# A change to a kernel

A Trainium2 kernel in raw Bass. Each change is traced through the code before it is run; then its result is given, and at the end why.

## The inputs

From the reference program:

~~~python
D_MODEL = 1024
BATCH = 1
SEQ = 256
DEPTH = 2
DEC_BATCH = 8
DEC_SEQ = 8
PAST_LEN = 1024
PAGE_SIZE = 128
N_MIXERS = 2
N_GDN_LAYERS = (DEPTH + 1) // 2
N_NSA_LAYERS = DEPTH // 2
RMS_EPS = 1e-6
GDN_QK_HEADS = 8
GDN_V_HEADS = 16
GDN_DK = 128
GDN_DV = 128
GDN_QK_DIM = GDN_QK_HEADS * GDN_DK
GDN_V_DIM = GDN_V_HEADS * GDN_DV
GDN_CONV_CH = 2 * GDN_QK_DIM + GDN_V_DIM
GDN_CONV_W = 4
GDN_CHUNK = 64
GDN_PROJ = GDN_CONV_CH + GDN_V_DIM + 2 * GDN_V_HEADS
NSA_HEADS = 16
NSA_KV_GROUPS = 4
NSA_GROUP_SIZE = NSA_HEADS // NSA_KV_GROUPS
NSA_DH = 64
NSA_Q_DIM = NSA_HEADS * NSA_DH
NSA_KV_DIM = NSA_KV_GROUPS * NSA_DH
NSA_N_KV = 6
NSA_N_GATES = 3
NSA_PROJ = NSA_Q_DIM + NSA_N_KV * NSA_KV_DIM + NSA_N_GATES * NSA_HEADS
CMP_STRIDE = 16
CMP_LEN = 2 * CMP_STRIDE
CMP_HIDDEN = 256
SEL_BLOCK = 64
SEL_TOPN = 8
WINDOW = 512
NSA_Q_BLOCK = 64
NEG_INF = -1e30
FORCE_SCORE = 1e9
D_FF = 2816
FFN_CONV_W = 3
kernel_name = "hybrid_gdn_nsa_convffn_step"
~~~

The reference program's inputs, by name, type and shape:

~~~text
x_prompt: float32 [1, 256, 1024]
x_sample: float32 [8, 8, 1024]
cache_nsa_kv: float32 [1, 80, 128, 4, 4, 64]
cache_nsa_win: float32 [1, 8, 512, 2, 4, 64]
state_gdn_s: float32 [1, 8, 16, 128, 128]
state_gdn_conv: float32 [1, 8, 3, 4096]
state_ffn_conv: float32 [2, 8, 2, 2816]
page_table: int32 [8, 8]
gdn_norm: float32 [1, 1024]
gdn_w_in: float32 [1, 1024, 6176]
gdn_conv_w: float32 [1, 4, 4096]
gdn_a_log: float32 [1, 16]
gdn_dt_bias: float32 [1, 16]
gdn_out_norm: float32 [1, 128]
gdn_w_out: float32 [1, 2048, 1024]
nsa_norm: float32 [1, 1024]
nsa_w_in: float32 [1, 1024, 2608]
nsa_cmp_pe: float32 [1, 2, 32, 64]
nsa_cmp_w1: float32 [1, 2, 32, 64, 256]
nsa_cmp_w2: float32 [1, 2, 256, 64]
nsa_w_out: float32 [1, 1024, 1024]
ffn_norm: float32 [2, 1024]
ffn_w_up: float32 [2, 1024, 5632]
ffn_conv_w: float32 [2, 3, 2816]
ffn_w_down: float32 [2, 2816, 1024]
final_norm: float32 [1024]
~~~

## The kernel

This version passes the check below. Parts that the changes do not touch are left out, as marked.

~~~python
from contextlib import ExitStack
import numpy as np
import concourse.bass as bass
from concourse import mybir
ALU = mybir.AluOpType
ACT = mybir.ActivationFunctionType
F32 = mybir.dt.float32
F32R = mybir.dt.float32r
I32 = mybir.dt.int32
AX = mybir.AxisListType
P = 128
D = 1024
KD = D // P
TP, NB, TQ = 256, 8, 8
TS = NB * TQ
T = TP + TS
# ... lines 17 to 23 left out
FF = 2816
# ... lines 25 to 27 left out
HEADS, GROUPS, DH = 16, 4, 64
REP = HEADS // GROUPS
Q_DIM = HEADS * DH
# ... lines 31 to 39 left out
PCMP = PSUB - 1
# ... lines 41 to 45 left out
RING = 4
# ... lines 47 to 135 left out
        self.sem, self.order, self.at, self.first = sem, order, 0, len(order) if lag else 1 if loop else 0
        self.index = {name: n for n, name in enumerate(order)}
        assert len(self.index) == len(order)
    def step(self, name):
        assert self.order[self.at] == name, (name, self.order[self.at])
        self.at = (self.at + 1) % len(self.order)
        return 1
    def count(self, name, it=0):
        return it * len(self.order) + self.index[name] + 1 + self.first
    def all_before(self, it, extra=0):
        return it * len(self.order) + extra + self.first
# ... lines 147 to 164 left out
def build(nc, ins, outs, where, base_cols):
    ctx = ExitStack()
    with ctx:
        def sem(name):
            return ctx.enter_context(nc.semaphore(name))
        def steps(name, order, loop=False, lag=False):
            return Steps(sem(name), order, loop, lag)
# ... lines 172 to 176 left out
        psum = ctx.enter_context(nc.psum_tensor("psum", [P, 8, 512], F32))
# ... lines 178 to 248 left out
        for tb, rows in ((0, P), (1, P), (2, TS)):
# ... lines 250 to 268 left out
        S1 = dict(pe=steps("turned", [f"g{n}" for n in range(7)] + ["sum"] + [f"g{n}" for n in range(7, NTURN)]),
                  dve=steps("turned_copied_dve", ["g0", "g2", "half0", "quarter0", "tile0", "g4", "half1", "quarter1", "tile1",
                                                  "half2", "quarter2", "tile2", "g6", "inverse"] + [f"scaled{k}" for k in range(KD)]),
                  act=steps("turned_copied_act", ["g1", "square0", "g3", "square1", "g5", "square2", "root", "g7", "g8", "g9", "g10", "g11"]))
# ... lines 273 to 287 left out
            pe.matmul(psum[:, SUM_BANK, 0:T], ones, rinv, start=True, stop=True).then_inc(pe_steps.sem, pe_steps.step("sum"))
# ... lines 289 to 370 left out
                self.pe_steps = steps(f"{name}_summed", ["sum"])
# ... lines 372 to 398 left out
                pe.matmul(psum[:, SUM_BANK, 0:T], ones, rinv, start=True, stop=True).then_inc(self.pe_steps.sem, self.pe_steps.step("sum"))
            def act_root(self, act):
                act.wait_ge(self.pe_steps.sem, self.pe_steps.count("sum"))
# ... lines 402 to 437 left out
        def stream(sp, name, source, only=None):
# ... lines 439 to 494 left out
        def multiply_unit(pe, name, i, j, tile, high, low, kn, lanes=(0, 1), from_tile=None):
            w = UNITS[name][0] + j
            pe.wait_ge(lo_done, w + 4 * i + 1)
            lo, hi = ring_lo[w % RING], (hi_wide if "down" in name else hi_ring)[w % RING]
# ... lines 499 to 562 left out
        def pe_gdn_in(pe):
# ... lines 564 to 579 left out
            for half in range(2):
                for k in range(KD):
                    cols = slice(half * VH, (half + 1) * VH)
# ... lines 583 to 681 left out
        def dve_gates(dve):
# ... lines 683 to 722 left out
            turned = psum[:, 5, 0:3 * 4 * VH].rearrange("p (u c h) -> p u c h", u=3, c=4)
# ... lines 724 to 753 left out
        W3 = 3 * P
        kS = space.take(W3)
        qS = space.take(T)
        hd = []
# ... lines 758 to 765 left out
        ktok = space.take(3, P)
# ... lines 767 to 771 left out
        row_src = [hd[h]["rows"][32 * h:32 * h + VH] for h in range(2)]
        row_ones = [ones[32 * h:32 * h + VH, :] for h in range(2)]
        o_heads = qkv[:, 2 * QKH:, :]
        SMALL, LEVELS = 5, 7
        head_size = 320 + 3 * W3 + 3 * T + W3 + 2 * P + NB * P + 6 * P
        pair_of = lambda at, n: space.take(2, head_size, off=scratch + W3 + T)[:, :, at:at + n].rearrange("p h (c q j) -> p h c q j", q=4, j=32)
        at_blocks, bts_blocks = pair_of(T + W3, W3), pair_of(T + 2 * W3, W3)
        compact = [const("spare")[:, 192 * x:192 * (x + 1)] for x in range(4)]
# ... lines 780 to 786 stand in the diff
            dve=steps("core_dve", both(["bts", "d", "cd", "at1"]) + ["atc", "ya", "yb", "x0"] + both(["at2"])
# ... lines 788 to 795 stand in the diff
        w1 = space.take(2, 16, CHID, off=at)
# ... lines 797 to 800 left out
        TURNED = 2
        turned = [space.take(4 * P, off=at + x * 4 * P) for x in range(TURNED)]
        turned_low = [rounded(f"turned_low{x}", turned[x]) for x in range(TURNED)]
        at += TURNED * 4 * P
        turned_high = [rounded(f"turned_high{x}", space.take(4 * P, off=o)) for x, o in ((0, at), (1, where["spare"][0] + 768))]
# ... lines 806 to 818 left out
        cmp_out = [sem("compressed_keys_stored"), sem("compressed_values_stored")]
# ... lines 820 to 827 stand in the diff
# ... lines 828 to 830 left out
            def load_raw(g, v, x, taken=None):
                for n in range(2 * NPG):
                    page = sp.value_load(pages_sb[0:1, bass.ds(2 * NPG * g + NB * NPG * v + n, 1)], min_val=0, max_val=NPOOL - 1)
                    if n == 0 and taken is not None:
                        sp.wait_ge(C["pe"].sem, taken)
                    src = kv_sub[bass.ds(page, 1)].rearrange("o n s c -> (o n) s c")[:, 8 * x:8 * x + 8, v * KV_DIM:(v + 1) * KV_DIM]
                    sp.dma_start(raw[x][8 * n:8 * n + 8], src).then_inc(raw_in[x], 16)
            def store_pair(g, v):
                i = g + 4 * v
                for h in range(2):
# ... lines 841 to 847 stand in the diff
                    sp.dma_start(cv_dram[:, bass.ds(2 * g, 2), :], cv_stage).then_inc(cmp_out[1], 16)
            def next_raw(g, v, x, i):
                load_raw(g, v, x, taken=C["pe"].count(f"t{4 * x + 3}", i))
            def load_w1_values(m):
                sp.wait_ge(C["pe"].sem, C["pe"].count(f"u{m}", 3))
                rows = ins["nsa_cmp_w1"][0, 1].rearrange("s d h -> (s d) h").rearrange("(a c p) h -> c p a h", p=P, a=2)
                sp.dma_start(w1[:, 0].rearrange("p (a c) h -> p c a h", a=2)[:, m], rows[m]).then_inc(w1_values_in[m], 16)
            new = outs["gdn_s_sample"].rearrange("l b h k v -> (l h) k b v")
            first = outs["gdn_s_prompt"].rearrange("l b h k v -> (l b h) k v")
            for x in range(2):
                load_raw(0, 0, x)
            for v in range(2):
# ... lines 860 to 867 left out
# ... lines 868 to 874 stand in the diff
# ... lines 875 to 881 left out
        def pe_bias_columns(pe):
            pe.wait_ge(bias_act, 1)
            for t in range(2):
# ... lines 885 to 908 stand in the diff
                                 start=(m == 0 and half == 0 and part == "low_weights"), stop=(m == 7 and half == 1 and part == "low_rows"))
                if part == "low_rows" and half == 1:
                    if t == 1:
                        last.then_inc(C["pe"].sem, C["pe"].step(f"u{m}"))
                    elif m == 7:
# ... lines 914 to 921 stand in the diff
                        for e in range(2):
                            g = 2 * x + e
                            last = pe.matmul(psum[64 * e:64 * e + DH, T_BANK, x * NC2:(x + 1) * NC2], w2_cmp[:, t, :],
                                             cmp_hid[t][:, group_at(g):group_at(g) + NC2], start=(t == 0), stop=(t == 1))
            else:
                for g in range(GROUPS):
                    for t in range(2):
                        for b in range(2):
# ... lines 930 to 974 stand in the diff
                for n in range(lo, hi):
                    hidden_part(pe, i, v, n)
            pe.wait_ge(act_steps.sem, act_steps.count("q", i - 1))
            pe.wait_ge(dve_steps.sem, dve_steps.count("qkd1", i - 1))
            for rhs, b in ((kS, 0), (qS, 1)):
# ... lines 980 to 1005 stand in the diff
                    pe.wait_ge(dve_steps.sem, dve_steps.count(ready, i))
                    pe.matmul(psum[0:32, bank, 4 * P - 8:4 * P], compact[1 if name == "cp" else 3][:, 0:32], ident[:, 0:8], start=True, stop=True)
                    for h, c in blocks_of:
                        for q in range(4):
# ... lines 1010 to 1021 stand in the diff
                    pe.wait_ge(dve_steps.sem, dve_steps.count(f"Y{h}" if k == SMALL else f"x{k - 1}{h}", i))
# ... lines 1023 to 1029 stand in the diff
                        pe.wait_ge(dve_steps.sem, dve_steps.count(f"p{k}{h}", i))
                        for c0, n in chunk[:2]:
                            last = pe.matmul(psum[:, A_BANK[h], c0:c0 + n], d["Y"][:, c0:c0 + P], d["P"][:, c0:c0 + n], start=True, stop=True)
                        last.then_inc(pe_steps.sem, pe_steps.step(f"x{k}{h}"))
                for h in range(2):
# ... lines 1035 to 1038 left out
                    for c0, n in chunk[:2]:
# ... lines 1040 to 1047 stand in the diff
                for u in range(3):
                    last = pe.transpose(psum[:, A_BANK[h], u * P:(u + 1) * P], hd[h]["v"][:, u * P:(u + 1) * P], ident)
# ... lines 1050 to 1056 stand in the diff
                for b in range(4):
                    for x in range(2):
                        for e in range(2):
                            last = pe.matmul(psum[64 * x + 32 * e:64 * x + 32 * e + 32, B_BANK[h], 3 * P:4 * P], kqmask[:, e, b, x, :],
                                             hd[h]["S0"][:, 4 * e + b, :], start=(b == 0), stop=(b == 3))
                last.then_inc(pe_steps.sem, pe_steps.step(f"ks{h}"))
            for h in range(2):
                d = hd[h]
                pe.wait_ge(dve_steps.sem, dve_steps.count(f"rs{h}", i))
                pe.wait_ge(act_steps.sem, act_steps.count(f"r{h}", i))
# ... lines 1067 to 1073 stand in the diff
                pe.wait_ge(act_steps.sem, act_steps.count(f"qs{h}", i))
                pe.matmul(psum[:, B_BANK[h], 0:P], d["kdec"][:, 0, :], d["vn"][:, 0, :], start=True, stop=True).then_inc(pe_steps.sem, pe_steps.step(f"s1{h}"))
            turn_rows(pe, i, 7)
            for h in range(2):
# ... lines 1078 to 1089 stand in the diff
                pe.matmul(psum[:, B_BANK[h], 3 * P:4 * P], d["kdec"][:, 1, :], d["vn"][:, 1, :], start=True, stop=True).then_inc(pe_steps.sem, pe_steps.step(f"s2{h}"))
            for h in range(2):
                d, o = hd[h], psum[:, A_BANK[h], :]
                pe.matmul(o[:, 0:P], d["vn"][:, 0, :], d["qkd"][:, 0:P], start=True, stop=True)
                pe.matmul(o[:, P:TP], d["vn"][:, 1, :], d["qkd"][:, P:TP], start=True, stop=False)
# ... lines 1095 to 1101 stand in the diff
                pe.wait_ge(act_steps.sem, act_steps.count(f"o{h}", i))
                pe.wait_ge(dve_steps.sem, dve_steps.count(f"s2{h}", i))
                for x, b in ((0, A_BANK[h]), (1, B_BANK[h])):
# ... lines 1105 to 1114 stand in the diff
            act.wait_ge(bias_pe, 1)
            act.copy(bias_rows, psum[:, 6, 0:CHID]).then_inc(bias_act, 1)
            act.wait_ge(bias_pe, 2)
            act.copy(pe_bias, psum[:, 4, 0:4]).then_inc(bias_act, 1)
# ... lines 1119 to 1155 stand in the diff
                for u in range(3):
                    r = P if u < 2 else TS
                    last = act.activation(hd[h]["R"][0:r, u, :], psum[0:r, A_BANK[h], u * P:(u + 1) * P], ACT.Copy,
                                          scale=gtok[0:r, u, C_B, bass.ds(2 * i + h, 1)])
                last.then_inc(act_steps.sem, act_steps.step(f"r{h}"))
            for h in range(2):
# ... lines 1162 to 1169 stand in the diff
            act.wait_ge(S5["pool"].sem, S5["pool"].count("kmask", i))
            for x in ("k", "q"):
# ... lines 1172 to 1178 stand in the diff
            dve_steps, pe_steps, act_steps, pool_steps = S5["dve"], S5["pe"], S5["act"], S5["pool"]
            dve.sem_inc(dve_steps.sem, dve_steps.first - 4)
            for h in range(2):
                rows_of(dve, 0, h).then_inc(dve_steps.sem, 2)
            dve.memset(kS[:, T:W3], 0.0).then_inc(pads, 1)
            for h in hd:
                for name in ("v", "at", "bts", "Y"):
                    dve.memset(h[name][:, T:W3], 0.0).then_inc(pads, 1)
# ... lines 1187 to 1190 left out
            with dve.Fori(0, QKH) as i:
                for h in range(2):
                    dve.wait_ge(pe_steps.sem, pe_steps.count(f"rows{h}", i))
                    dve.tensor_tensor(hd[h]["bts"][:, 0:T], psum[:, B_BANK[h], 0:T], const("strict3"), ALU.mult).then_inc(dve_steps.sem, dve_steps.step(f"bts{h}"))
# ... lines 1195 to 1197 left out
                        last = dve.tensor_scalar(hd[h]["dec"][:, c0:c0 + n], psum[:, A_BANK[h], c0:c0 + n], col(P, u, C_G, i, h), 0.0,
                                                 ALU.subtract, ALU.min)
# ... lines 1200 to 1202 left out
                    dve.tensor_tensor(hd[h]["dec"], hd[h]["dec"], const("causal3"), ALU.mult).then_inc(dve_steps.sem, dve_steps.step(f"cd{h}"))
# ... lines 1204 to 1206 left out
                        dve.wait_ge(pe_steps.sem, pe_steps.count("gram", i))
# ... lines 1208 to 1258 left out
                        dve.tensor_tensor(pair(hd[h]["P"][:, 0:n]), pair(psum[:, A_BANK[h], 0:n]),
                                          const(f"level{k}").unsqueeze(1).to_broadcast([P, 2, P]), ALU.mult).then_inc(dve_steps.sem, dve_steps.step(f"p{k}{h}"))
# ... lines 1261 to 1279 left out
                for h in range(2):
                    dve.wait_ge(pe_steps.sem, pe_steps.count(f"ks1{h}", i))
                    dve.scalar_tensor_tensor(out=hd[h]["R"][:, 1, :], in0=psum[:, B_BANK[h], P:2 * P], scalar=col(P, 1, C_N, i, h),
                                                    in1=hd[h]["R"][:, 1, :], op0=ALU.mult, op1=ALU.add).then_inc(dve_steps.sem, dve_steps.step(f"r1{h}"))
                for h in range(2):
                    dve.wait_ge(pe_steps.sem, pe_steps.count(f"v1{h}", i))
                    dve.tensor_copy(hd[h]["vn"][:, 1, :], psum[:, B_BANK[h], 2 * P:3 * P]).then_inc(dve_steps.sem, dve_steps.step(f"vn1{h}"))
                for h in range(2):
# ... lines 1288 to 1290 left out
                    dve.scalar_tensor_tensor(out=hd[h]["S"][:, 1, :], in0=hd[h]["S"][:, 0, :], scalar=hd[h]["egc"][:, TP - 1:TP],
                                                    in1=psum[:, B_BANK[h], 3 * P:4 * P], op0=ALU.mult, op1=ALU.add).then_inc(dve_steps.sem, dve_steps.step(f"s2{h}"))
# ... lines 1293 to 1295 left out
                for h in range(2):
                    dve.wait_ge(pe_steps.sem, pe_steps.count(f"snew{h}", i))
                    dve.wait_ge(pool_steps.sem, pool_steps.count(f"s0g{h}", i))
# ... lines 1299 to 1310 stand in the diff
        def split_w1(pool, v, m):
            part = lambda ap: ap.rearrange("p (a c) h -> p c a h", a=2)[:, m]
            if v:
                pool.wait_ge(w1_values_in[m], 16)
# ... lines 1315 to 1331 stand in the diff
                last = pool.tensor_tensor(kqmask[:, :, :, x, :], four.unsqueeze(1).to_broadcast([P, 2, 4, 32]),
                                          src[:, TP:T].rearrange("p (e c) -> p e c", e=2).unsqueeze(2).to_broadcast([P, 2, 4, 32]), ALU.mult)
            last.then_inc(pool_steps.sem, pool_steps.step("kmask"))
            pool.wait_ge(state_out, STATES * i + 16)
# ... lines 1336 to 1351 stand in the diff
        SPREAD_BANKS = (4, 5, 6, 7)
        S6 = dict(pe=steps("gate_norm_pe", [f"sum{g}" for g in range(8)] + [f"wide{j}" for j in range(VH)]),
                  act=steps("gate_norm_act", [f"sq{g}" for g in range(8)] + ["root"]),
# ... lines 1355 to 1357 left out
        def act_gate_norm(act):
            for g in range(8):
                if g >= 2:
                    act.wait_ge(S6["pe"].sem, S6["pe"].count(f"sum{g - 2}"))
# ... lines 1362 to 1416 left out
        def ffn_stage(l, norm, next_norm):
# ... lines 1418 to 1426 left out
            rows = space.take(FF, parts=18, off=dead)
# ... lines 1428 to 1446 left out
            def pe(eng):
                def unit(i, j, from_tile=None):
                    multiply_unit(eng, up, i, j, tile, h_high, lambda k: low_rounded[:, k, :], KD, from_tile=from_tile)
                def turn_tail(i, j, done):
# ... lines 1451 to 1453 left out
                    ins_ = eng.transpose(psum[0:nt, 4, j * P:(j + 1) * P], tails[:, j, 0:nt], ident)
# ... lines 1455 to 1568 left out
        def nsa_stages():
# ... lines 1570 to 1607 left out
            def stream_in(sp):
                w0 = UNITS["nsa_in"][0]
                w = ins["nsa_w_in"][0].rearrange("(k p) n -> p k n", p=P)
                for n in range(10):
                    sp.wait_ge(unit_done, w0 + n - RING + 1)
                    sl = slot(w0 + n)[:, 0:KD * 256]
                    if n < 4:
                        c0 = (n // 2) * 512 + (n % 2) * P
                        views = [(sl.rearrange("p (k r h d) -> p k r h d", k=KD, r=2, h=2)[:, :, r, h, :],
                                  w[:, :, c0 + 256 * h + DH * r:c0 + 256 * h + DH * (r + 1)]) for h in range(2) for r in range(2)]
                    else:
                        c0 = Q_DIM + (n - 4) * 256
# ... lines 1620 to 1875 left out
            X_BANK, T_BANK_K, Y_BANK, Z_BANK, P_BANK = (0, 1, 2), 3, 4, 5, (6, 7)
# ... lines 1877 to 2174 left out
                dve.wait_ge(a.sem, a.count("is", it))
# ... lines 2176 to 2370 left out
            def copy(eng, kind):
                for n in range(6):
                    if n % 2 == (kind == "dve"):
                        dst, src = y[:, n // 2, 512 * (n % 2):512 * (n % 2) + 512], psum[:, Y_BANK[n], :]
                        scale = inv_rows[:, n // 2:n // 2 + 1]
                        ins_ = eng.tensor_scalar(dst, src, scale, None, ALU.mult) if kind == "dve" else eng.activation(dst, src, ACT.Copy, scale=scale)
                        ins_.then_inc(s[kind].sem, s[kind].step(f"g{n}"))
# ... lines 2378 to 2594 left out
def kernel(**inputs):
# ... lines 2596 to 2607 left out
    outs = {name: nc.dram_tensor(f"out_{name}_dram", shape, _mybir.dt.float32, kind="ExternalOutput").ap()
# ... lines 2609 to 2612 left out
~~~

## The check

Each version is built for the chip and then run in the instruction-level simulator with its race detector on. The run must end, and the outputs must be finite and agree with the reference within bounds. A version can fail by a data race, a semaphore race, a deadlock, NaN or inf, wrong values, a read of memory that it has not written, or a refusal by the build. The simulator fills memory that was never written with NaN and refuses most reads of bytes that still belong to an earlier tile. The race detector takes semaphore waits and drains, with what follows from them, as order. Queue order serves between TensorE's matmuls and transposes, except in the row-tile case below; on another engine it does not order a compute instruction's write after an earlier compute instruction's read, whatever the distance. It also counts as data races, when nothing orders them, two engines on one PSUM bank and 32-partition quadrant, reads included; two matmuls from different row tiles of one tiling mode into one bank and quadrant; and two Pool instructions in which different Q7 cores both read or both write the same 16 partitions, the cores being counted from each operand's start partition. A wait on an engine's compute instruction covers its earlier compute instructions. Most reads of SBUF or PSUM bytes last written under another tensor's name are refused, padding included.

## Change 1, to the kernel above

~~~diff
--- before.py
+++ after.py
@@ -780,7 +780,7 @@
         at_c, X_c, Y_c, P_c = (x.rearrange("p (h c j) -> p h c j", h=2, c=3) for x in compact)
         both = lambda names: [f"{x}{h}" for x in names for h in range(2)]
         S5 = dict(
-            pe=steps("core_pe", ["gram0", "ktok", "gram"] + both(["rows"])
+            pe=steps("core_pe", ["gram0", "gram"] + both(["rows"]) + ["ktok"]
                      + [f"{x}{k}" for k in range(1, SMALL) for x in ("cp", "cx")]
                      + [f"{x}{k}{h}" for k in range(SMALL, LEVELS) for x in "pxy" for h in range(2) if not (x == "x" and k == LEVELS - 1)]
                      + both(["vtok", "ks", "v0", "s1", "ks1", "v1", "s2", "o"]) + both(["snew"]), lag=True),
@@ -788,8 +788,8 @@
                       + ["cp1"] + both(["qkd"]) + ["cx1", "cy1"] + both(["qd"]) + [f"{x}{k}" for k in range(2, SMALL) for x in ("cp", "cx", "cy")]
                       + both(["X", "Y"]) + [f"{x}{k}{h}" for k in range(SMALL, LEVELS) for x in "pxy" for h in range(2) if not (x == "x" and k == LEVELS - 1)]
                       + both(["rs", "vn0", "vns", "s1", "r1", "vn1", "s2", "row"]) + both(["snew"]), lag=True),
-            act=steps("core_act", both(["v"]) + ["ktok"] + both(["egc", "dec", "kdec", "r"]) + both(["qs"]) + both(["o"]) + ["k", "q"], lag=True),
-            pool=steps("core_pool", ["lo0", "lo1", "kmask"] + [f"lo{m}" for m in range(2, 7)] + ["s0g0", "s0g1", "lo7", "spread0", "spread1"], lag=True))
+            act=steps("core_act", both(["egc", "dec"]) + ["ktok"] + both(["v", "kdec", "r"]) + both(["qs"]) + both(["o"]) + ["k", "q"], lag=True),
+            pool=steps("core_pool", ["lo1", "kmask"] + [f"lo{m}" for m in range(2, 7)] + ["s0g0", "s0g1", "lo7", "spread0", "spread1", "lo0next"], lag=True))
         NC2 = 2 * NCMP
         UNITS_CMP = NB
         at = idle_at
@@ -820,8 +820,18 @@
         raw_in = [sem("raw_first_half_in"), sem("raw_second_half_in")]
         bias_pe, bias_act = sem("pe_bias_product"), sem("pe_bias_copied")
         C = dict(
-            pe=steps("cmp_pe", ["t0", "t1", "u0"] + [x for m in range(2, 8) for x in (f"t{m}", f"u{m - 1}")] + ["h0", "u7", "o"], lag=True),
-            act=steps("cmp_act", [f"{x}{m}" for m in range(8) for x in "cr"] + ["h0", "h1", "s"], loop=True))
+            pe=steps("cmp_pe", ["t1", "u0", "o_prev", "t2", "u1"] + [x for m in range(3, 8) for x in (f"t{m}", f"u{m - 1}")] + ["t0next", "h0", "u7"], lag=True),
+            act=steps("cmp_act", ["c1", "r1", "s_prev"] + [f"{x}{m}" for m in range(2, 8) for x in "cr"] + ["c0next", "r0next", "h0", "h1"], lag=True))
+        def c_count(eng, name, u):
+            if name in ("t0", "c0", "r0"):
+                if isinstance(u, int) and u == 0:
+                    return C[eng].first - (name == "c0")
+                return C[eng].count(f"{name}next", u - 1)
+            if name in ("o", "s"):
+                return C[eng].count(f"{name}_prev", u + 1)
+            return C[eng].count(name, u)
+        def low_rows_count(m, u):
+            return S5["pool"].count("lo0next", u - 1) if m == 0 else S5["pool"].count(f"lo{m}", u)
         H_BANK, T_BANK = (5, 6), 7
         def sp_compress(sp):
             sp.wait_ge(ab_done, 1)
@@ -841,7 +851,7 @@
                     sp.wait_ge(S5["dve"].sem, S5["dve"].count(f"snew{h}", i))
                     sp.dma_start(new[bass.ds(2 * i + h, 1)].rearrange("o k b v -> (o k) b v"), hd[h]["S0"]).then_inc(state_out, 16)
                     sp.dma_start(first[bass.ds(2 * i + h, 1)].rearrange("o k v -> (o k) v"), hd[h]["S"][:, 1, :]).then_inc(state_out, 16)
-                sp.wait_ge(C["act"].sem, C["act"].count("s", i))
+                sp.wait_ge(C["act"].sem, c_count("act", "s", i))
                 if v == 0:
                     sp.dma_start(ck_dram[:, :, bass.ds(NC2 * g, NC2)], ck_stage).then_inc(cmp_out[0], 16)
                 else:
@@ -868,7 +878,7 @@
                 store_pair(3, v)
                 if v == 0:
                     next_raw(0, 1, 1, 3)
-            sp.wait_ge(C["pe"].sem, C["pe"].count("o", UNITS_CMP - 1))
+            sp.wait_ge(C["pe"].sem, c_count("pe", "o", UNITS_CMP - 1))
         bias_rows = const("spare")[:, 768:768 + CHID]
         def pe_bias_products(pe):
             pe.wait_ge(w1_in, 48)
@@ -885,24 +895,32 @@
                 for odd in range(2):
                     last = pe.matmul(psum[:, 4, t:4:2], bias_rows[:, t * P:(t + 1) * P], ident[:, 32 * odd:32 * odd + 65:64], start=(odd == 0), stop=(odd == 1))
             last.then_inc(bias_pe, 1)
-        def turn_rows(pe, u, m):
+        def turn_rows(pe, u, m, first=False):
             if m % 4 == 0:
                 pe.wait_ge(raw_in[m // 4], 256 * (u + 1))
-            pe.wait_ge(C["act"].sem, C["act"].count(f"c{m - 1}", u) if m else C["act"].all_before(u))
+            if m == 0:
+                if not first:
+                    pe.wait_ge(C["act"].sem, c_count("act", "c7", u - 1))
+            elif m == 2 and not first:
+                pe.wait_ge(C["act"].sem, c_count("act", "s", u - 1))
+            else:
+                pe.wait_ge(C["act"].sem, c_count("act", f"c{m - 1}", u))
             for j in range(4):
                 c0 = (j % 2) * P
                 last = pe.transpose(psum[:, T_BANK, j * P:(j + 1) * P], raw[m // 4][:, 2 * (m % 4) + j // 2, c0:c0 + P], ident)
-            last.then_inc(C["pe"].sem, C["pe"].step(f"t{m}"))
+            last.then_inc(C["pe"].sem, C["pe"].step(f"t{m}" if m else "t0next") if m or not first else 1)
         HIGH_FIRST = ([(t, half, part) for t in range(2) for half in range(2) for part in ("low_weights", "high_weights")]
                       + [(t, half, "low_rows") for t in range(2) for half in range(2)])
         def hidden_part(pe, u, v, n):
             m, piece = n // 4, n % 4
             if piece == 0:
                 pe.wait_ge(w1_split, 8 * v + m + 1)
-                pe.wait_ge(C["act"].sem, C["act"].count(f"r{m}", u))
+                pe.wait_ge(C["act"].sem, c_count("act", f"r{m}", u))
+                if m == 0:
+                    pe.wait_ge(C["act"].sem, c_count("act", "h1", u - 1))
             for t, half, part in HIGH_FIRST[3 * piece:3 * piece + 3]:
                 if part == "low_rows" and t == 0 and half == 0:
-                    pe.wait_ge(S5["pool"].sem, S5["pool"].count(f"lo{m}", u))
+                    pe.wait_ge(S5["pool"].sem, low_rows_count(m, u))
                 weights = w1_low if part == "low_weights" else w1_high
                 rows = (turned_low if part == "low_rows" else turned_high)[m % TURNED][:, 8 * half:8 * half + 4 * NC2]
                 last = pe.matmul(psum[:, H_BANK[t], 0:4 * NC2], weights[:, 8 * half + m, t * P:(t + 1) * P], rows,
@@ -914,8 +932,10 @@
                         last.then_inc(C["pe"].sem, C["pe"].step("h0"))
         def group_at(g):
             return (4 * (g % 2) + 2 * (g // 2)) * NCMP
-        def compressed_rows(pe, u, v):
-            pe.wait_ge(C["act"].sem, C["act"].count("h1", u))
+        def compressed_rows(pe, u, v, last_unit=False):
+            pe.wait_ge(C["act"].sem, c_count("act", "h1", u))
+            if not last_unit:
+                pe.wait_ge(C["act"].sem, c_count("act", "c1", u + 1))
             if v == 0:
                 for x in range(GROUPS // 2):
                     for t in range(2):
@@ -930,45 +950,53 @@
                             c0 = group_at(g) + b * NCMP
                             last = pe.matmul(psum[64 * b:64 * b + NCMP, T_BANK, g * DH:(g + 1) * DH], cmp_hid[t][:, c0:c0 + NCMP],
                                              w2_cmp[:, 2 + t, :], start=(t == 0), stop=(t == 1))
-            last.then_inc(C["pe"].sem, C["pe"].step("o"))
-        def copy_turned_rows(act, u, m):
-            act.wait_ge(C["pe"].sem, C["pe"].count(f"t{m}", u))
-            act.wait_ge(C["pe"].sem, C["pe"].count(f"u{m - 2}", u) if m >= 2 else C["pe"].count(f"u{m + 6}", u - 1))
+            last.then_inc(C["pe"].sem, 1 if last_unit else C["pe"].step("o_prev"))
+        def copy_turned_rows(act, u, m, first=False):
+            act.wait_ge(C["pe"].sem, c_count("pe", f"t{m}", u))
+            act.wait_ge(C["pe"].sem, c_count("pe", f"u{m - 2}", u) if m >= 2 else c_count("pe", f"u{m + 6}", u - 1))
+            step = lambda x: 1 if first else C["act"].step(f"{x}{m}" if m else f"{x}0next")
             for s2 in range(2):
                 for g2 in range(2):
                     src = psum[64 * g2:64 * g2 + DH, T_BANK, 256 * s2:256 * (s2 + 1)].rearrange("p (x n) -> p n x", x=4)
                     dst = turned[m % TURNED][64 * s2:64 * s2 + DH].rearrange("p (n g x) -> p n g x", g=2, x=4)[:, :, g2, :]
                     last = act.copy(dst, src)
-            last.then_inc(C["act"].sem, C["act"].step(f"c{m}"))
-            act.wait_ge(C["act"].sem, C["act"].count(f"c{m}", u))
-            act.copy(turned_high[m % TURNED], turned[m % TURNED]).then_inc(C["act"].sem, C["act"].step(f"r{m}"))
+            last.then_inc(C["act"].sem, step("c"))
+            act.wait_ge(C["act"].sem, c_count("act", f"c{m}", u))
+            act.copy(turned_high[m % TURNED], turned[m % TURNED]).then_inc(C["act"].sem, step("r"))
         def hidden_silu(act, u, v, t):
             act.wait_ge(C["pe"].sem, C["pe"].count("h0" if t == 0 else "u7", u))
-            act.wait_ge(C["pe"].sem, C["pe"].count("o", u - 1))
+            act.wait_ge(C["pe"].sem, c_count("pe", "o", u - 1))
             act.activation(cmp_hid[t].rearrange("p (x n) -> p x n", x=8), psum[:, H_BANK[t], 0:4 * NC2].rearrange("p (n x) -> p x n", x=8), ACT.Silu, bias=pe_bias[:, 2 * v + t:2 * v + t + 1]).then_inc(C["act"].sem, C["act"].step(f"h{t}"))
-        def stage_compressed(act, g, u, v):
-            act.wait_ge(C["pe"].sem, C["pe"].count("o", u))
+        def stage_compressed(act, g, u, v, last_unit=False):
+            act.wait_ge(C["pe"].sem, c_count("pe", "o", u))
             act.wait_ge(cmp_out[v], 16 * (g + 1))
             if v == 0:
                 ins_ = act.copy(ck_stage, psum[:, T_BANK, 0:2 * NC2].rearrange("p (a b) -> p a b", a=2))
             else:
                 for b in range(2):
                     ins_ = act.copy(cv_stage[:, b, :], psum[64 * b:64 * b + NCMP, T_BANK, 0:KV_DIM])
-            ins_.then_inc(C["act"].sem, C["act"].step("s"))
+            ins_.then_inc(C["act"].sem, 1 if last_unit else C["act"].step("s_prev"))
         state_in, state_out, pads = sem("states_in"), sem("states_out"), sem("core_pads")
         GQ_BANK, A_BANK, B_BANK = 0, (1, 3), (2, 4)
         G_COLS, Q_COLS = slice(P * 3, P * 3 + TS), slice(P * 3 + TS, P * 4)
         STATES = 64
         def pe_core(pe):
             pe.sem_inc(S5["pe"].sem, S5["pe"].first)
-            pe.sem_inc(C["pe"].sem, C["pe"].first)
+            pe.sem_inc(C["pe"].sem, C["pe"].first - 1)
             pe.wait_ge(pads, 11)
             pe_bias_columns(pe)
             pe.wait_ge(bias_act, 2)
-            for v in range(2):
-                with pe.Fori(0, 4) as g:
-                    pe_core_pair(pe, g + 4 * v, v)
-        def pe_core_pair(pe, i, v):
+            turn_rows(pe, 0, 0, first=True)
+            pe_core_pair(pe, 0, 0, "first")
+            with pe.Fori(1, 4) as i:
+                pe_core_pair(pe, i, 0)
+            pe_core_pair(pe, 4, 1)
+            with pe.Fori(5, 7) as i:
+                pe_core_pair(pe, i, 1)
+            pe_core_pair(pe, 7, 1, "last")
+            compressed_rows(pe, 7, 1, last_unit=True)
+        def pe_core_pair(pe, i, v, place=None):
+            before = 0 if place != "first" and (v == 0 or isinstance(i, int) and i == 4) else 1
             pe_steps, dve_steps, act_steps, pool_steps = S5["pe"], S5["dve"], S5["act"], S5["pool"]
             chunk = [(0, P), (P, P), (TP, TS)]
             def fill(lo, hi):
@@ -980,26 +1008,32 @@
                 for c0, n in chunk[:2]:
                     last = pe.matmul(psum[:, GQ_BANK, b * TP + c0:b * TP + c0 + n], kS[:, c0:c0 + P], rhs[:, c0:c0 + n], start=True, stop=True)
             last.then_inc(pe_steps.sem, pe_steps.step("gram0"))
+            turn_rows(pe, i, 1)
+            fill(0, 1)
             pe.wait_ge(dve_steps.sem, dve_steps.all_before(i))
+            for rhs, cols in ((kS, G_COLS), (qS, Q_COLS)):
+                last = pe.matmul(psum[:, A_BANK[0], cols], kS[:, TP:TP + P], rhs[:, TP:T], start=True, stop=True)
+            last.then_inc(pe_steps.sem, pe_steps.step("gram"))
+            for q, banks in ((0, A_BANK), (1, B_BANK)):
+                for h in range(2):
+                    last = pe.matmul(psum[:, banks[h], 0:T], row_ones[h], row_src[h][:, q, :], start=True, stop=True)
+                    if q == 1:
+                        last.then_inc(pe_steps.sem, pe_steps.step(f"rows{h}"))
+            fill(1, 4)
+            if place != "first":
+                compressed_rows(pe, i - 1, before)
+            else:
+                C["pe"].step("o_prev")
+                pe.sem_inc(C["pe"].sem, 1)
+            pe.wait_ge(dve_steps.sem, dve_steps.count("bts1", i))
             for u in range(3):
                 last = pe.transpose(psum[:, B_BANK[1], u * P:(u + 1) * P], kS[:, u * P:(u + 1) * P], ident)
             last.then_inc(pe_steps.sem, pe_steps.step("ktok"))
-            for rhs, cols in ((kS, G_COLS), (qS, Q_COLS)):
-                last = pe.matmul(psum[:, A_BANK[0], cols], kS[:, TP:TP + P], rhs[:, TP:T], start=True, stop=True)
-            last.then_inc(pe_steps.sem, pe_steps.step("gram"))
-            turn_rows(pe, i, 0)
-            pe.wait_ge(dve_steps.sem, dve_steps.all_before(i))
-            for q, banks in ((0, A_BANK), (1, B_BANK)):
-                for h in range(2):
-                    if q == 1 and h == 1:
-                        pe.wait_ge(act_steps.sem, act_steps.count("ktok", i))
-                    last = pe.matmul(psum[:, banks[h], 0:T], row_ones[h], row_src[h][:, q, :], start=True, stop=True)
-                    if q == 1:
-                        last.then_inc(pe_steps.sem, pe_steps.step(f"rows{h}"))
-            turn_rows(pe, i, 1)
-            fill(0, 4)
-            turn_rows(pe, i, 2)
-            fill(4, 8)
+            turn_rows(pe, i, 2, first=place == "first")
+            fill(4, 10)
+            turn_rows(pe, i, 3)
+            fill(10, 12)
+            pe.wait_ge(act_steps.sem, act_steps.count("ktok", i))
             for k in range(1, SMALL):
                 blocks_of = [(h, c) for h in range(2) for c in range(3 if k < 3 else 2)]
                 for name, bank, a, b, ready in (("cp", B_BANK[0], at_c, X_c, "x0" if k == 1 else f"cy{k - 1}"), ("cx", B_BANK[1], Y_c, P_c, f"cp{k}")):
@@ -1010,12 +1044,11 @@
                             r = slice(32 * q, 32 * q + 32)
                             last = pe.matmul(psum[r, bank, 32 * (3 * h + c):32 * (3 * h + c) + 32], a[r, h, c, :], b[r, h, c, :], start=True, stop=True)
                     last.then_inc(pe_steps.sem, pe_steps.step(f"{name}{k}"))
-                    n = 8 + 2 * (k - 1) + (name == "cx")
-                    if n % 4 == 1:
-                        turn_rows(pe, i, 3 + (n - 8) // 4)
+                    n = 12 + 2 * (k - 1) + (name == "cx")
                     fill(n, n + 1)
-            turn_rows(pe, i, 5)
-            fill(16, 18)
+                    if n in (13, 17):
+                        turn_rows(pe, i, 4 if n == 13 else 5)
+            fill(20, 21)
             for k in range(SMALL, LEVELS):
                 for h in range(2):
                     d = hd[h]
@@ -1023,7 +1056,7 @@
                     for c0, n in chunk[:2]:
                         last = pe.matmul(psum[:, A_BANK[h], c0:c0 + n], d["at"][:, c0:c0 + P], d["X"][:, c0:c0 + n], start=True, stop=True)
                     last.then_inc(pe_steps.sem, pe_steps.step(f"p{k}{h}"))
-                fill(18 if k == SMALL else 20, 19 if k == SMALL else 21)
+                fill(21 if k == SMALL else 23, 22 if k == SMALL else 24)
                 if k < LEVELS - 1:
                     for h in range(2):
                         d = hd[h]
@@ -1040,8 +1073,8 @@
                         last = pe.matmul(psum[:, B_BANK[h], c0:c0 + n], d["P"][:, c0:c0 + P], d["Y"][:, c0:c0 + n], start=True, stop=True)
                     last.then_inc(pe_steps.sem, pe_steps.step(f"y{k}{h}"))
                 if k == SMALL:
-                    fill(19, 20)
                     turn_rows(pe, i, 6)
+                    fill(22, 23)
             for h in range(2):
                 pe.wait_ge(act_steps.sem, act_steps.count(f"v{h}", i))
                 pe.wait_ge(dve_steps.sem, dve_steps.count(f"p{LEVELS - 1}{h}", i))
@@ -1050,7 +1083,7 @@
                 last.then_inc(pe_steps.sem, pe_steps.step(f"vtok{h}"))
             for h in range(2):
                 if h == 0:
-                    fill(21, 22)
+                    fill(24, 25)
                     pe.wait_ge(pool_steps.sem, pool_steps.count("kmask", i))
                     pe.wait_ge(state_in, 32 * (i + 1))
                 pe.wait_ge(dve_steps.sem, dve_steps.count(f"y{LEVELS - 1}{h}", i))
@@ -1067,7 +1100,7 @@
                 pe.matmul(psum[:, A_BANK[h], 0:P], d["Y"][:, 0:P], d["R"][:, 0, :], start=True, stop=True)
                 last = pe.matmul(psum[0:TS, A_BANK[h], P:2 * P], d["Y"][0:TS, TP:T], d["R"][0:TS, 2, :], start=True, stop=True)
                 last.then_inc(pe_steps.sem, pe_steps.step(f"v0{h}"))
-            fill(22, 24)
+            fill(25, 27)
             for h in range(2):
                 d = hd[h]
                 pe.wait_ge(dve_steps.sem, dve_steps.count(f"vn0{h}", i))
@@ -1078,12 +1111,17 @@
                 d = hd[h]
                 pe.wait_ge(dve_steps.sem, dve_steps.count(f"s1{h}", i))
                 pe.matmul(psum[:, B_BANK[h], P:2 * P], kS[:, P:2 * P], d["S"][:, 0, :], start=True, stop=True).then_inc(pe_steps.sem, pe_steps.step(f"ks1{h}"))
-            fill(24, 26)
+            fill(27, 28)
             for h in range(2):
                 d = hd[h]
                 pe.wait_ge(dve_steps.sem, dve_steps.count(f"r1{h}", i))
                 pe.matmul(psum[:, B_BANK[h], 2 * P:3 * P], d["Y"][:, P:2 * P], d["R"][:, 1, :], start=True, stop=True).then_inc(pe_steps.sem, pe_steps.step(f"v1{h}"))
-            fill(26, 28)
+            if place != "last":
+                turn_rows(pe, i + 1, 0)
+            else:
+                C["pe"].step("t0next")
+                pe.sem_inc(C["pe"].sem, 1)
+            fill(28, 30)
             for h in range(2):
                 d = hd[h]
                 pe.wait_ge(dve_steps.sem, dve_steps.count(f"vn1{h}", i))
@@ -1095,7 +1133,7 @@
                 pe.matmul(o[:, P:TP], d["S"][:, 0, :], d["qd"][:, P:TP], start=False, stop=True)
                 last = pe.matmul(o[:, TP:T], d["vn"][:, 2, :], d["qkd"][:, TP:T], start=True, stop=True)
                 last.then_inc(pe_steps.sem, pe_steps.step(f"o{h}"))
-            fill(28, 32)
+            fill(30, 32)
             for h in range(2):
                 d = hd[h]
                 pe.wait_ge(pool_steps.sem, pool_steps.count(f"spread{h}", i))
@@ -1105,10 +1143,9 @@
                     r = slice(32 * x, 32 * x + 32)
                     last = pe.matmul(psum[:, b, :], d["kdec"][r, 2, :], d["spread"][r].rearrange("p a b -> p (a b)"), start=True, stop=True)
                 last.then_inc(pe_steps.sem, pe_steps.step(f"snew{h}"))
-            compressed_rows(pe, i, v)
         def act_core(act):
             act.sem_inc(S5["act"].sem, S5["act"].first - 2)
-            act.sem_inc(C["act"].sem, 1)
+            act.sem_inc(C["act"].sem, C["act"].first - 2)
             act.sem_inc(state_out, 16)
             act.sem_inc(cmp_out[0], 16)
             act.sem_inc(cmp_out[1], 16)
@@ -1119,37 +1156,50 @@
             act.wait_ge(bias_act, 2)
             for x in ("k", "q"):
                 take(act, 0, x).then_inc(S5["act"].sem, 1)
-            for v in range(2):
-                with act.Fori(0, 4) as g:
-                    act_core_pair(act, g, g + 4 * v, v)
+            copy_turned_rows(act, 0, 0, first=True)
+            act_core_pair(act, 0, 0, 0, "first")
+            with act.Fori(1, 4) as i:
+                act_core_pair(act, i, i, 0)
+            act_core_pair(act, 4, 4, 1)
+            with act.Fori(5, 7) as i:
+                act_core_pair(act, i - 4, i, 1)
+            act_core_pair(act, 7, 7, 1, "last")
+            stage_compressed(act, 3, 7, 1, last_unit=True)
         def take(act, i, x):
             if x == "k":
                 return act.copy(kS[:, 0:T], one(qkv[:, bass.ds(QKH + i, 1), :]))
             return act.copy(qS, one(qkv[:, bass.ds(i, 1), :]))
-        def act_core_pair(act, g, i, v):
+        def act_core_pair(act, g, i, v, place=None):
             act_steps, dve_steps, pe_steps = S5["act"], S5["dve"], S5["pe"]
+            copy_turned_rows(act, i, 1)
+            for h in range(2):
+                act.wait_ge(pe_steps.sem, pe_steps.count(f"rows{h}", i))
+                act.wait_ge(S5["pool"].sem, S5["pool"].all_before(i))
+                act.activation(hd[h]["egc"], psum[:, A_BANK[h], 0:T], ACT.Exp).then_inc(act_steps.sem, act_steps.step(f"egc{h}"))
+            if place == "first":
+                C["act"].step("s_prev")
+                act.sem_inc(C["act"].sem, 1)
+            elif isinstance(i, int) and i == 4:
+                stage_compressed(act, 3, 3, 0)
+            else:
+                stage_compressed(act, g - 1, i - 1, v)
+            for h in range(2):
+                act.wait_ge(dve_steps.sem, dve_steps.count(f"d{h}", i))
+                act.activation(hd[h]["dec"], hd[h]["dec"], ACT.Exp).then_inc(act_steps.sem, act_steps.step(f"dec{h}"))
+            act.wait_ge(pe_steps.sem, pe_steps.count("ktok", i))
+            act.copy(ktok, psum[:, B_BANK[1], 0:W3].rearrange("p (u c) -> p u c", u=3)).then_inc(act_steps.sem, act_steps.step("ktok"))
+            copy_turned_rows(act, i, 2)
             act.wait_ge(S5["pool"].sem, S5["pool"].count("spread1", i - 1))
             act.wait_ge(pe_steps.sem, pe_steps.all_before(i))
             for h in range(2):
                 act.copy(hd[h]["v"][:, 0:T], one(qkv[:, bass.ds(2 * QKH + 2 * i + h, 1), :])).then_inc(act_steps.sem, act_steps.step(f"v{h}"))
-            act.wait_ge(pe_steps.sem, pe_steps.count("ktok", i))
-            act.copy(ktok, psum[:, B_BANK[1], 0:W3].rearrange("p (u c) -> p u c", u=3)).then_inc(act_steps.sem, act_steps.step("ktok"))
-            copy_turned_rows(act, i, 0)
-            for h in range(2):
-                act.wait_ge(pe_steps.sem, pe_steps.count(f"rows{h}", i))
-                act.wait_ge(S5["pool"].sem, S5["pool"].all_before(i))
-                act.activation(hd[h]["egc"], psum[:, A_BANK[h], 0:T], ACT.Exp).then_inc(act_steps.sem, act_steps.step(f"egc{h}"))
-            for h in range(2):
-                act.wait_ge(dve_steps.sem, dve_steps.count(f"d{h}", i))
-                act.activation(hd[h]["dec"], hd[h]["dec"], ACT.Exp).then_inc(act_steps.sem, act_steps.step(f"dec{h}"))
-            copy_turned_rows(act, i, 1)
-            copy_turned_rows(act, i, 2)
+            copy_turned_rows(act, i, 3)
             act.wait_ge(act_steps.sem, act_steps.count("ktok", i))
             for h in range(2):
                 for u in range(3):
                     last = act.activation(hd[h]["kdec"][:, u, :], ktok[:, u, :], ACT.Copy, scale=gtok[:, u, C_E, bass.ds(2 * i + h, 1)])
                 last.then_inc(act_steps.sem, act_steps.step(f"kdec{h}"))
-            for m in range(3, 6):
+            for m in range(4, 7):
                 copy_turned_rows(act, i, m)
             for h in range(2):
                 act.wait_ge(pe_steps.sem, pe_steps.count(f"vtok{h}", i))
@@ -1162,8 +1212,12 @@
                 act.wait_ge(pe_steps.sem, pe_steps.count(f"ks{h}", i))
                 act.activation(hd[h]["vn"][TS:P, 2, :], psum[TS:P, B_BANK[h], 3 * P:4 * P], ACT.Copy,
                                scale=gtok[TS:P, 2, C_N, bass.ds(2 * i + h, 1)]).then_inc(act_steps.sem, act_steps.step(f"qs{h}"))
-            copy_turned_rows(act, i, 6)
             copy_turned_rows(act, i, 7)
+            if place != "last":
+                copy_turned_rows(act, i + 1, 0)
+            else:
+                for x in ("c0next", "r0next"):
+                    act.sem_inc(C["act"].sem, C["act"].step(x))
             for h in range(2):
                 act.wait_ge(pe_steps.sem, pe_steps.count(f"o{h}", i))
                 act.copy(one(o_heads[:, bass.ds(2 * i + h, 1), :]), psum[:, A_BANK[h], 0:T]).then_inc(act_steps.sem, act_steps.step(f"o{h}"))
@@ -1172,7 +1226,6 @@
                 take(act, i + 1, x).then_inc(act_steps.sem, act_steps.step(x))
             hidden_silu(act, i, v, 0)
             hidden_silu(act, i, v, 1)
-            stage_compressed(act, g, i, v)
         def rows_of(dve, i, h):
             return dve.tensor_scalar(row_src[h], rows4[:, 0:2, :], ident[0:VH, bass.ds(2 * i + h, 1)], None, ALU.mult)
         def dve_core(dve):
@@ -1299,12 +1352,14 @@
                     x = hd[h]["S0"].rearrange("p (x a) b -> p x (a b)", x=2)
                     dve.tensor_tensor(x, x, psum[:, A_BANK[h]:A_BANK[h] + 2, :], ALU.add).then_inc(dve_steps.sem, dve_steps.step(f"snew{h}"))
         def pool_core(pool):
-            pool.sem_inc(S5["pool"].sem, S5["pool"].first)
-            for v in range(2):
-                if v:
-                    pool_core_pair(pool, 0, 4, 1, split=True)
-                with pool.Fori(v, 4) as g:
-                    pool_core_pair(pool, g, g + 4 * v, v)
+            pool.sem_inc(S5["pool"].sem, S5["pool"].first - 1)
+            low_rows(pool, 0, 0).then_inc(S5["pool"].sem, 1)
+            with pool.Fori(0, 4) as i:
+                pool_core_pair(pool, i, 0)
+            pool_core_pair(pool, 4, 1, split=True)
+            with pool.Fori(5, 7) as i:
+                pool_core_pair(pool, i, 1)
+            pool_core_pair(pool, 7, 1, last=True)
             pool.wait_ge(state_out, STATES * QKH + 16)
             for v in range(2):
                 pool.wait_ge(cmp_out[v], 8 * UNITS_CMP + 16)
@@ -1315,17 +1370,19 @@
             pool.tensor_copy(part(w1_high), part(w1[:, 0])).then_inc(w1_rounded, 1)
             pool.wait_ge(w1_rounded, 8 * v + m + 1)
             pool.tensor_tensor(part(w1_low), part(w1[:, 0]), part(w1_high), ALU.subtract).then_inc(w1_split, 1)
-        def pool_core_pair(pool, g, i, v, split=False):
-            def low_rows(m):
+        def low_rows(pool, u, m):
+            pool.wait_ge(C["act"].sem, c_count("act", f"r{m}", u))
+            return pool.tensor_tensor(turned_low[m % TURNED], turned[m % TURNED], turned_high[m % TURNED], ALU.subtract)
+        def pool_core_pair(pool, i, v, split=False, last=False):
+            def low_part_of(m):
                 if split:
                     split_w1(pool, v, m)
-                pool.wait_ge(C["act"].sem, C["act"].count(f"r{m}", i))
-                pool.tensor_tensor(turned_low[m % TURNED], turned[m % TURNED], turned_high[m % TURNED], ALU.subtract).then_inc(
-                    pool_steps.sem, pool_steps.step(f"lo{m}"))
+                low_rows(pool, i, m).then_inc(pool_steps.sem, pool_steps.step(f"lo{m}"))
             pool_steps, dve_steps, pe_steps, act_steps = S5["pool"], S5["dve"], S5["pe"], S5["act"]
             st = ins["state_gdn_s"].rearrange("l b h k v -> (l h) k b v")
-            low_rows(0)
-            low_rows(1)
+            if split:
+                split_w1(pool, v, 0)
+            low_part_of(1)
             pool.wait_ge(act_steps.sem, act_steps.count("q", i - 1))
             for x, src in ((0, kS), (1, qS)):
                 four = const("col_seq").rearrange("p (b c) -> p b c", b=NB)[:, 0:4, 0:32]
@@ -1336,16 +1393,20 @@
             for h in range(2):
                 pool.dma_start(hd[h]["S0"], st[bass.ds(2 * i + h, 1)].rearrange("o k b v -> (o k) b v")).then_inc(state_in, 16)
             for m in range(2, 7):
-                low_rows(m)
+                low_part_of(m)
             for h in range(2):
                 pool.wait_ge(pe_steps.sem, pe_steps.count(f"ks{h}", i))
                 pool.tensor_tensor(hd[h]["S0"], hd[h]["S0"],
                                    hd[h]["egc"][:, TP + TQ - 1:T:TQ].unsqueeze(2).to_broadcast([P, NB, P]), ALU.mult).then_inc(pool_steps.sem, pool_steps.step(f"s0g{h}"))
-            low_rows(7)
+            low_part_of(7)
             for h in range(2):
                 pool.wait_ge(dve_steps.sem, dve_steps.count(f"vns{h}", i))
                 pool.tensor_tensor(hd[h]["spread"][0:TS], hd[h]["vn"][0:TS, 2, :].unsqueeze(1).to_broadcast([TS, 4, P]),
                                    const("tok_four", TS).unsqueeze(2).to_broadcast([TS, 4, P]), ALU.mult).then_inc(pool_steps.sem, pool_steps.step(f"spread{h}"))
+            if last:
+                pool.sem_inc(pool_steps.sem, pool_steps.step("lo0next"))
+            else:
+                low_rows(pool, i + 1, 0).then_inc(pool_steps.sem, pool_steps.step("lo0next"))
         space.at = scratch
         sq6 = [space.take(2, T) for _ in range(2)]
         inv16 = space.take(T, parts=VH)
~~~

### Trace

1. The hunks, in the diff's order.
 - Step lists: `ktok` moves after `rows` on PE. On ACT, `egc`/`dec` come first, then `ktok`, then `v`. Pool starts at `lo1` and ends with `lo0next`.
 - `C` lists: PE now has 18 names and ACT 19, both with `lag=True`. `c_count` and `low_rows_count` map unit names onto the shifted `..next` and `.._prev` names.
 - `store_pair` and the end of `sp_compress` use `c_count`.
 - `turn_rows`, `hidden_part`, `compressed_rows`, `copy_turned_rows`, `hidden_silu` and `stage_compressed` get shifted waits (banks 5, 6, 7; `turned`, `turned_high`, `cmp_hid`, `ck_stage`, `cv_stage`).
 - `pe_core` and `pe_core_pair`: units 0, 4 and 7 are peeled; `ktok` uses bank 4 after `bts1`; the fills are renumbered.
 - `act_core` and `act_core_pair`: the same peeling, with the staging of the previous unit inside the next one.
 - `pool_core`: `low_rows` is hoisted out, and `lo0next` runs one unit ahead.

2. Does the PE step order hold in `Steps.step`? A part has 12 matmuls in four pieces, and `u{m}` comes at n = 4m+3. Code order: t1, fill(0,1), fill(1,4) gives u0, o_prev, t2, fill(4,10) gives u1 at n=7, t3, fill(10,12) gives u2. The cp/cx loop covers n=12..19, with t4 after 13, u3 at 15, t5 after 17 and u4 at 19. Then come 20, 21, t6, 22, 23 (u5), 24, 25–26, t7, 27 (u6), t0next, 28–29, and 30–31 (h0, u7). This is exactly the list. For ACT, c1 r1, s_prev, c2..r7, c0next r0next, h0 h1 also matches. The assertions close.

3. Starting values. PE: `pe.sem_inc(C["pe"].sem, C["pe"].first - 1)` gives 17, and the peeled t0 makes 18, which is `c_count("pe","t0",0)`. ACT: 17 plus c0 and r0 gives 18 and 19, matching `first - 1` and `first`. Pool: 12 plus the first `low_rows` gives 13, which is `count("lo0next", -1)` with 13 names. They agree.

4. Bank 7: does `compressed_rows(i-1)` overwrite rows that ACT still has to copy? It waits for `h1` of i-1 and `c1` of i, so t1's rows are already copied out. t2 then waits for `s` of i-1, so the staging read has ended. t0next waits for c7. Ordered.

5. Banks 5 and 6: the first matmul of a unit now precedes the old end-of-unit order. `if m == 0: pe.wait_ge(C["act"].sem, c_count("act", "h1", u - 1))` puts it after the SiLU read. For u=0 the value is 19, already reached. Closed.

6. Bank 4: `rows1` writes it, DVE reads it for `bts1`, and PE transposes into it after `count("bts1", i)`. ACT reads it after `ktok`. PE waits for ACT's `ktok` before the cp/cx loop writes bank 4 again. Closed.

7. `turned[0]` is rewritten by c0next. ACT waits for `u6` of the same unit, whose low-row matmuls waited for `lo6`, so Pool's read of `turned[0]` is over too. `turned_low[0]` is rewritten after r0next, hence after u6 as well. Closed.

8. Peeled placeholders: `pe.sem_inc(C["pe"].sem, 1)` for `o_prev`, and on ACT and Pool the same for names skipped in the first or last unit. Can such an increment stand in for an unfinished earlier one? The Trainium skill's PSUM page says a sequencer-only increment waits only for dispatch, not completion, of earlier engine instructions. For PE's `o_prev`, ACT's c2 first waits for t2 at 18+4=22, which needs all four increments, so the following `u0` wait is covered. For ACT's `s_prev` after r1, Pool's wait for r1 (21) could be met by c1 plus the placeholder if r1 were still in flight, but ACT waits for `rows` and issues two `egc` activations in between on a strict FIFO. In the last unit, r7 is followed directly by two `sem_inc`s while Pool waits for r7: a possible semaphore race. How the simulator orders `sem_inc` is not shown. Left open as a possibility late in unit 7.

9. Staging waits. `stage_compressed` has `act.wait_ge(cmp_out[v], 16 * (g + 1))`, so the group index passed decides the count. The supply: `act_core` adds 16 to each `cmp_out`, and `store_pair` adds 16 per unit with one DMA, giving 16 + 4·16 = 80 after four units. The end of `pool_core` agrees: `8 * UNITS_CMP + 16` = 80.
 - Unit 1: `act_core_pair(act, i, i, 0)` has g=1, stages g-1=0, and waits for 16. Met.
 - Unit 3: stages group 2 and waits for 48 on `cmp_out[0]`; by then 16+32=48. Met.
 - Unit 4: the branch `isinstance(i, int) and i == 4` calls `stage_compressed(act, 3, 3, 0)`, which waits for 64. Three stores give 64. Met.
 - Units 5, 6: `act_core_pair(act, i - 4, i, 1)` has g=1, 2, and waits for 16 and 32 on `cmp_out[1]`. Met.
 - Unit 7: the call is `act_core_pair(act, 7, 7, 1, "last")`, so g=7, not 3. The `else` branch calls `stage_compressed(act, g - 1, i - 1, v)` = (6, 6, 1), and the wait is 16·7 = 112 on `cmp_out[1]`.

10. Can `cmp_out[1]` reach 112? The increments are the initial 16 and one of 16 per value unit. By this point only units 4 and 5 can be stored (48), because unit 6 needs this very staging. Even the final total is 80. Does any line inside `act_core_pair` rebind g? The printed body uses g only in that call. The closing `stage_compressed(act, 3, 7, 1, last_unit=True)` passes the right group, 3, but stands behind the blocked instruction. The wait is never met.

11. What follows: ACT stops in unit 7 before `s_prev`. SP's `store_pair` for unit 6 waits on `c_count("act","s",6)`, which is that step. PE's t2 of unit 7 waits on `s` of 6. DVE and Pool soon need ACT's `dec` and r2. No engine can proceed, whatever the timing.

12. Remaining place: loading of the second raw half follows `store_pair(3, v)`. That store needs only t0 and t1 of the next unit, from the first raw half. The surrounding SP lines are left out and the verdict does not rest on them.

13. Weighing: the unit-7 wait for 112 on a semaphore that tops out at 80 is certain on every schedule. The r7 placeholder of step 8 lies behind that wait in ACT's order, so it is never reached. The other reorderings closed. The forecast is a hang in the last core pair.

Verdict before the run: it deadlocks (chance of passing: 2 in 100).

### Result

The version failed with a semaphore race.

~~~text
SemaphoreRace: PE (I-4129) increments semaphore 158:cmp_pe from 20 to 21 and is not ordered after Activation (I-11078)'s wait for it >= 19, which can be met by PE (I-4105) (incremented it to 19) and also by this update: on hardware the wait may pass after either.
~~~

## Why change 1 failed

Another version passed the same check. Against the failing version (the hunks that bear on the fault; 5 others are left out):

~~~diff
--- before.py
+++ after.py
@@ -828,6 +828,8 @@
                     return C[eng].first - (name == "c0")
                 return C[eng].count(f"{name}next", u - 1)
             if name in ("o", "s"):
+                if isinstance(u, int) and u == UNITS_CMP - 1:
+                    return C[eng].all_before(UNITS_CMP, 1)
                 return C[eng].count(f"{name}_prev", u + 1)
             return C[eng].count(name, u)
         def low_rows_count(m, u):
@@ -911,7 +913,7 @@
             last.then_inc(C["pe"].sem, C["pe"].step(f"t{m}" if m else "t0next") if m or not first else 1)
         HIGH_FIRST = ([(t, half, part) for t in range(2) for half in range(2) for part in ("low_weights", "high_weights")]
                       + [(t, half, "low_rows") for t in range(2) for half in range(2)])
-        def hidden_part(pe, u, v, n):
+        def hidden_part(pe, u, v, n, none_follows=None):
             m, piece = n // 4, n % 4
             if piece == 0:
                 pe.wait_ge(w1_split, 8 * v + m + 1)
@@ -927,7 +929,10 @@
                                  start=(m == 0 and half == 0 and part == "low_weights"), stop=(m == 7 and half == 1 and part == "low_rows"))
                 if part == "low_rows" and half == 1:
                     if t == 1:
-                        last.then_inc(C["pe"].sem, C["pe"].step(f"u{m}"))
+                        done = C["pe"].step(f"u{m}")
+                        if none_follows:
+                            done += C["pe"].step(none_follows)
+                        last.then_inc(C["pe"].sem, done)
                     elif m == 7:
                         last.then_inc(C["pe"].sem, C["pe"].step("h0"))
         def group_at(g):
@@ -1001,7 +1006,7 @@
             chunk = [(0, P), (P, P), (TP, TS)]
             def fill(lo, hi):
                 for n in range(lo, hi):
-                    hidden_part(pe, i, v, n)
+                    hidden_part(pe, i, v, n, {("first", 3): "o_prev", ("last", 27): "t0next"}.get((place, n)))
             pe.wait_ge(act_steps.sem, act_steps.count("q", i - 1))
             pe.wait_ge(dve_steps.sem, dve_steps.count("qkd1", i - 1))
             for rhs, b in ((kS, 0), (qS, 1)):
@@ -1022,9 +1027,6 @@
             fill(1, 4)
             if place != "first":
                 compressed_rows(pe, i - 1, before)
-            else:
-                C["pe"].step("o_prev")
-                pe.sem_inc(C["pe"].sem, 1)
             pe.wait_ge(dve_steps.sem, dve_steps.count("bts1", i))
             for u in range(3):
                 last = pe.transpose(psum[:, B_BANK[1], u * P:(u + 1) * P], kS[:, u * P:(u + 1) * P], ident)
@@ -1163,7 +1162,7 @@
             act_core_pair(act, 4, 4, 1)
             with act.Fori(5, 7) as i:
                 act_core_pair(act, i - 4, i, 1)
-            act_core_pair(act, 7, 7, 1, "last")
+            act_core_pair(act, 3, 7, 1, "last")
             stage_compressed(act, 3, 7, 1, last_unit=True)
         def take(act, i, x):
             if x == "k":
@@ -1359,7 +1352,7 @@
             pool_core_pair(pool, 4, 1, split=True)
             with pool.Fori(5, 7) as i:
                 pool_core_pair(pool, i, 1)
-            pool_core_pair(pool, 7, 1, last=True)
+            pool_core_pair(pool, 7, 1, is_last=True)
             pool.wait_ge(state_out, STATES * QKH + 16)
             for v in range(2):
                 pool.wait_ge(cmp_out[v], 8 * UNITS_CMP + 16)
@@ -1373,7 +1366,7 @@
         def low_rows(pool, u, m):
             pool.wait_ge(C["act"].sem, c_count("act", f"r{m}", u))
             return pool.tensor_tensor(turned_low[m % TURNED], turned[m % TURNED], turned_high[m % TURNED], ALU.subtract)
-        def pool_core_pair(pool, i, v, split=False, last=False):
+        def pool_core_pair(pool, i, v, split=False, is_last=False):
             def low_part_of(m):
                 if split:
                     split_w1(pool, v, m)
@@ -1403,9 +1396,7 @@
                 pool.wait_ge(dve_steps.sem, dve_steps.count(f"vns{h}", i))
                 pool.tensor_tensor(hd[h]["spread"][0:TS], hd[h]["vn"][0:TS, 2, :].unsqueeze(1).to_broadcast([TS, 4, P]),
                                    const("tok_four", TS).unsqueeze(2).to_broadcast([TS, 4, P]), ALU.mult).then_inc(pool_steps.sem, pool_steps.step(f"spread{h}"))
-            if last:
-                pool.sem_inc(pool_steps.sem, pool_steps.step("lo0next"))
-            else:
+            if not is_last:
                 low_rows(pool, i + 1, 0).then_inc(pool_steps.sem, pool_steps.step("lo0next"))
         space.at = scratch
         sq6 = [space.take(2, T) for _ in range(2)]
~~~

The message shows `cmp_pe` going from 20 to 21. PE starts at 17; the peeled t0 makes 18, t1 19, u0 20, and the fourth increment is unit 0's placeholder `pe.sem_inc(C["pe"].sem, 1)` for `o_prev`. I-4129 is that instruction, and I-4105 is t1's last transpose. The wait for 19 is ACT's `act.wait_ge(C["pe"].sem, c_count("pe", f"t{m}", u))` for t1.

Between t1 and the placeholder, PE waits for nothing that follows ACT's t1 wait. Other units run `compressed_rows`, which waits for `c1`. A `sem_inc` rides on no engine instruction, so while t1 is still in flight it can lift 18 to 19.

The repair deletes the placeholder. `hidden_part` now takes `none_follows`, and `fill` passes `o_prev` at n = 3, so the u0 matmul adds both counts at completion. TensorE matmuls complete in program order, so this cures the race rather than silencing the check.

A chip is exposed too. The Trainium skill's PSUM page says a sequencer-only increment can fire with the matmul still in flight, so ACT could read bank 7 early (not run).

The trace in hindsight. Step 8 named the mechanism but tested the wrong waits: "ACT's c2 first waits for t2 at 18+4=22". ACT's earlier wait for t1, at 19, was never checked against the placeholder. Step 8 also cleared `s_prev` by ACT's FIFO, which does not hold back a sequencer increment.

The hang in steps 9–11 is real by the code (112 against at most 80), but lies in unit 7, behind the race. The passing version calls `act_core_pair(act, 3, 7, 1, "last")`.

Step 3's starting values are right, but no step saw that `c_count` for unit 7 asks 165 of PE (`o`) and 174 of ACT (`s`), while the final values are 163 and 172. The repair uses `all_before(UNITS_CMP, 1)`.

Step 7's claim that `turned_low[0]` is rewritten after r0next is false; its waits on `u6` and `lo6` stand. In `pool_core_pair`, `last = pool.tensor_tensor(kqmask...` overwrites the parameter `last`, so `if last:` presumably holds in every unit and `turned_low[0]` is not recomputed for part 0 of the next unit. The repair renames it `is_last`. None of these three was run.

To carry over. When a peeled iteration replaces a skipped engine step with a bare `sem_inc`, check every pending wait on that semaphore, starting with the lowest threshold, for one the bare increment could meet before earlier engine work completes.
